# A change to a kernel

A Trainium2 kernel in raw Bass. Each change is traced through the code before it is run; then its result is given, and at the end why.

## The inputs

From the reference program:

~~~python
D_MODEL = 2048
BATCH = 1
SEQ = 256
DEPTH = 1
DEC_BATCH = 1
DEC_SEQ = 32
PAST_LEN = 128
CHUNK = 64
HEAD_DIM = 64
H_A = 12
KV_A = 4
H_IDX = 8
D_IDX = 64
TOPK_MAX = 256
H_B = 10
KV_B = 2
WINDOW = 128
B_PREV = WINDOW // CHUNK
H_C = 10
C_PREV = 8
C_REACH = C_PREV * CHUNK
C_MAX_REL = 256
D_MIX = (H_A + H_B + H_C) * HEAD_DIM
D_FF = 5504
N_BUCKETS = 32
T5_MAX_DIST = 1024
EPS = 1e-6
NEG = -1e30
ATTN_SCALE = HEAD_DIM ** -0.5
IDX_SCALE = (H_IDX * D_IDX) ** -0.5
SPLIT_WIDTHS = (H_A * HEAD_DIM, KV_A * HEAD_DIM, KV_A * HEAD_DIM, H_IDX * D_IDX, D_IDX, H_IDX,
                H_B * HEAD_DIM, KV_B * HEAD_DIM, KV_B * HEAD_DIM,
                H_C * HEAD_DIM, H_C * HEAD_DIM, H_C * HEAD_DIM)
D_IN = sum(SPLIT_WIDTHS)
kernel_name = 'hybrid_streaming_encoder_step'
_drawn_inputs = setup_inputs
def setup_inputs(seed: int = 0) -> dict:
    key = jax.random.key(seed)
    ks = jax.random.split(key, 20)
    nrm = lambda k, shape, s: jax.random.normal(k, shape, jnp.float32) * s
    n_b = min(WINDOW, PAST_LEN)
    n_c = min(C_REACH, PAST_LEN)
    return {
        'x_prompt': nrm(ks[0], (BATCH, SEQ, D_MODEL), 1.0),
        'x_sample': nrm(ks[1], (DEC_BATCH, DEC_SEQ, D_MODEL), 1.0),
        'cache_a_k': nrm(ks[2], (DEPTH, DEC_BATCH, PAST_LEN, KV_A, HEAD_DIM), 1.0),
        'cache_a_v': nrm(ks[3], (DEPTH, DEC_BATCH, PAST_LEN, KV_A, HEAD_DIM), 1.0),
        'cache_a_kidx': nrm(ks[4], (DEPTH, DEC_BATCH, PAST_LEN, D_IDX), 1.0),
        'cache_b_k': nrm(ks[5], (DEPTH, DEC_BATCH, n_b, KV_B, HEAD_DIM), 1.0),
        'cache_b_v': nrm(ks[6], (DEPTH, DEC_BATCH, n_b, KV_B, HEAD_DIM), 1.0),
        'cache_c_k': nrm(ks[7], (DEPTH, DEC_BATCH, n_c, H_C, HEAD_DIM), 1.0),
        'cache_c_v': nrm(ks[8], (DEPTH, DEC_BATCH, n_c, H_C, HEAD_DIM), 1.0),
        'w_in': nrm(ks[9], (DEPTH, D_MODEL, D_IN), D_MODEL ** -0.5),
        'w_out': nrm(ks[10], (DEPTH, D_MIX, D_MODEL), D_MIX ** -0.5),
        'qk_norm': 1.0 + nrm(ks[11], (DEPTH, 6, HEAD_DIM), 0.01),
        'sinks': nrm(ks[12], (DEPTH, H_B), 0.5),
        'c_rel_bias': nrm(ks[13], (DEPTH, 2 * C_MAX_REL + 1, H_C), 0.1),
        't5_rel_bias': nrm(ks[14], (N_BUCKETS, H_A + H_B), 0.1),
        'norm_gains': 1.0 + nrm(ks[15], (DEPTH, 3, D_MODEL), 0.01),
        'w_ffn_gate': nrm(ks[16], (DEPTH, 2, D_MODEL, D_FF), D_MODEL ** -0.5),
        'w_ffn_up': nrm(ks[17], (DEPTH, 2, D_MODEL, D_FF), D_MODEL ** -0.5),
        'w_ffn_down': nrm(ks[18], (DEPTH, 2, D_FF, D_MODEL), D_FF ** -0.5),
    }
def setup_inputs(seed=0):
    import zlib
    import numpy as np
    out = dict(_drawn_inputs(seed))
    spreads = {}
    factors = {'qk_norm': 5.254, 'sinks': 8.0, 'c_rel_bias': 7.729, 't5_rel_bias': 4.903}
    for name, (base, spread) in spreads.items():
        noise = np.random.default_rng([zlib.crc32(name.encode()), seed]).standard_normal(out[name].shape)
        drawn = base * np.exp(spread * noise) if base else spread * noise
        out[name] = __import__('jax').numpy.asarray(drawn.astype(out[name].dtype))
    for name, factor in factors.items():
        out[name] = (out[name] * factor).astype(out[name].dtype)
    return out
~~~

## The kernel

This version passes the check below. Parts that the changes do not touch are left out, as marked.

~~~python
from contextlib import ExitStack
import numpy as np
import concourse.bass as bass
from concourse import mybir
ALU = mybir.AluOpType
ACT = mybir.ActivationFunctionType
AX_X = mybir.AxisListType.X
F32 = mybir.dt.float32
F32R = mybir.dt.float32r
P = 128
HD = 64
CHUNK = 64
H_A, KV_A, H_IDX, H_B, KV_B, H_C = 12, 4, 8, 10, 2, 10
T5_BUCKETS, T5_MAX_DIST, C_MAX_REL = 32, 1024, 256
EPS = 1e-6
NEG = -1e30
# ... lines 17 to 19 left out
VEC = 3 * P
# ... lines 21 to 32 left out
        self.name, self.strips, self.tiles, self.n0, self.ld0 = name, strips, tiles, n0, ld0
        self.more = more
def plan_phases(d_tiles, f_tiles):
    phases, n, ld = [], 0, 0
# ... lines 37 to 42 left out
    for ffn in range(2):
# ... lines 44 to 57 left out
def encoder_step(nc, xp, xs, cak, cav, caki, cbk, cbv, cck, ccv, w_in, w_out, qk_norm, sinks, c_bias, t5_bias,
                 gains, w_gate, w_up, w_down, onehot,
                 yp, ys, pak, pav, paki, pbk, pbv, pck, pcv, sak, sav, saki, sbk, sbv, sck, scv):
    T_P, D = xp.shape[1:]
    T_S = xs.shape[1]
    PAST = cak.shape[2]
    D_IN = w_in.shape[2]
    D_FF = w_gate.shape[3]
    NT = T_P + T_S
    DT, FT = D // P, D_FF // P
# ... lines 68 to 70 left out
    phases = plan_phases(DT, FT)
# ... lines 72 to 86 left out
    with ctx:
        def sb(name, shape, dt=F32, scope=ctx):
            return scope.enter_context(nc.sbuf_tensor(name, shape, dt))
        def sem(name):
            return ctx.enter_context(nc.semaphore(name))
        xT = sb("xT", [P, DT, NT])
        h_hi = sb("h_hi", [P, DT, NT], F32R)
        h_lo = sb("h_lo", [P, DT, NT], F32R)
# ... lines 95 to 97 left out
        with ExitStack() as ffn_scope:
            gu_hi = sb("gu_hi", [P, thirds[0], NT], F32R, ffn_scope)
            gu_lo = sb("gu_lo", [P, thirds[0], NT], F32R, ffn_scope)
        o_hi = sb("o_hi", [P, 16, NT], F32R)
        o_lo = sb("o_lo", [P, 16, NT], F32R)
        ident = sb("ident", [P, P])
        mean_d = sb("mean_d", [P, P])
        mean_hd = sb("mean_hd", [P, P])
        mean_hd2 = sb("mean_hd2", [P, 2])
        eps = sb("eps", [P, 1])
        g_cols = sb("g_cols", [P, 3 * DT])
        qk_cols = sb("qk_cols", [P, 6])
        sink_rows = sb("sink_rows", [P, 2, 5])
        neg_sinks = sb("neg_sinks", [P, 2, 5])
        rstd = sb("rstd", [P, NT])
# ... lines 113 to 118 stand in the diff
        kt_i = sb("kt_i", [P, KEYS])
        kt_c = sb("kt_c", [P, KEYS])
        kc_cache = sb("kc_cache", [P, 5, P])
        v_a = sb("v_a", [P, 4, 2 * P])
        v_b = sb("v_b", [P, 4, P])
        with ExitStack() as scope:
            xrow = sb("xrow", [P, 3, D], F32, scope)
        with ExitStack() as scope:
            g_act = sb("g_act", [P, NT], F32, scope)
            g_sig = sb("g_sig", [P, NT], F32, scope)
            u_act = sb("u_act", [P, NT], F32, scope)
# ... lines 130 to 144 left out
        with ExitStack() as scope:
            flip = sb("flip", [P, P], F32, scope)
# ... lines 147 to 150 left out
            c_rows = sb("c_rows", [P, 3, H_C], F32, scope)
            cache_rows = sb("cache_rows", [P, 9, P], F32, scope)
            vec_t5 = sb("vec_t5", [H_A + H_B, VEC], F32, scope)
            vec_c = sb("vec_c", [H_C, VEC], F32, scope)
# ... lines 155 to 167 left out
        CACHE_TILES = [(cache_rows[:, 0, :], kt_a[:, 0, T_P:T_P + PAST]), (cache_rows[:, 1, :], kt_a[:, 1, T_P:T_P + PAST]),
                       (cache_rows[:, 2, :], kt_i[:, T_P:T_P + PAST]), (cache_rows[:, 3, :], kt_b[:, T_P:T_P + PAST])]
        CACHE_TILES += [(cache_rows[:, 4 + i, :], kc_cache[:, i, :]) for i in range(5)]
        psum = [ctx.enter_context(nc.psum_tensor(f"bank{b}", [P, 512], F32)) for b in range(8)]
        bank_w = psum[0:2]
# ... lines 173 to 175 left out
        bank_m = psum[7]
        vec_dram = nc.dram_tensor("bias_vectors", (H_A + H_B + H_C, VEC), F32, kind="Internal").ap()
# ... lines 178 to 181 left out
        used = sem("strip_multiplied")
        evac = sem("product_read")
# ... lines 184 to 186 left out
        gains_in = sem("gains_loaded")
        small_in = sem("small_inputs_loaded")
        cache_in = sem("cache_rows_loaded")
        vcache_in = sem("v_cache_loaded")
        pool_built = sem("pool_constants_cleared")
        consts = sem("constants_built")
# ... lines 193 to 199 stand in the diff
        hlo_rdy = sem("h_lo_ready")
        rstd_rdy = sem("x_rstd_ready")
        sig_rdy = sem("silu_ready")
        gu_rdy = sem("gated_ready")
        guh_rdy = sem("gated_hi_ready")
        gul_rdy = sem("gated_lo_ready")
        m_done = sem("misc_bank_written")
        m_free = sem("misc_bank_read")
# ... lines 208 to 237 left out
        iacc = sem("index_scores_summed")
        mask_rdy = sem("selection_ready")
        y_tr = sem("y_transposed")
        y_cp = sem("y_copied")
        y_out = [sem("y_stored0"), sem("y_stored1")]
        pe_passed = sem("narrow_product_begins")
# ... lines 244 to 249 stand in the diff
        KEY0 = [0, 0, T_P]
        CONSTS = 3
        def strip_no(ph, j, s):
            return j * 2 + (ph.n0 + s)
        def half_tiles(ph, half):
            return (slice(0, 8), slice(8, ph.tiles))[half ^ (ph.name == "wo")]
        def following(ph, j, s):
            if s == 0:
                return ph, j, 1
            if isinstance(j, int) and j == ph.strips // 2 - 1:
                return (ph.next, 0, 0) if ph.next else None
            return ph, j + 1, 0
        def bodies(eng, ph, body, peel_first=False, strips=2):
# ... lines 263 to 302 left out
        def norm_source(name):
            kt, z, g = {"ka0": (kt_a[:, 0, :], z_prep[:, 0, :], 1), "ka1": (kt_a[:, 1, :], z_prep[:, 1, :], 1),
                        "kb": (kt_b[:, :], z_prep[:, 8, :], 3), "kc": (kt_c[:, :], z_k[:, :], 5)}[name]
            return z, g, [(kt[:, 0:T_P], slice(0, T_P), slice(0, P)), (kt[:, T_P + PAST:KEYS], slice(T_P, NT), slice(0, P))]
        def scale_no(kind, b, p):
            return b + 1 if kind == "cb" else b * 2 + (p - 4)
        def set_squares(b, which):
# ... lines 310 to 315 stand in the diff
        def _(sp):
            sp.dma_start(xrow[0:T_S, 2, :], xs[0]).then_inc(xs_in, 16)
            def load_x(c):
                cols = slice(c * D // 4, (c + 1) * D // 4)
                sp.dma_start(xrow[:, 0:2, cols], xp[0, :, cols].rearrange("(t p) c -> p t c", p=P)).then_inc(x_in[c], 16)
            def pieces(ph, j, s):
                half = [slice(0, 8), slice(8, ph.tiles)]
                m = ph.more
                if ph.name == "up":
                    w = (w_gate if s == 0 else w_up)[0, m["ffn"]].rearrange("(k p) n -> p k n", p=P)
                    col = bass.ds(j * P + m["f0"] * P, P)
                    return [(raw[s][:, k, :], w[:, k, col]) for k in half]
                if ph.name == "down":
                    f0, f1 = m["f0"], m["f0"] + m["size"]
                    w = w_down[0, m["ffn"], f0 * P:f1 * P].rearrange("(k p) n -> p k n", p=P)
# ... lines 331 to 349 left out
            def load(ph, j, s, what=None):
# ... lines 351 to 353 left out
                for dst, src in what or pieces(ph, j, s):
                    sp.dma_start(dst, src).then_inc(ld[s], 16)
            for ph in phases:
                if ph.name in ("up", "down"):
                    first = 1 if ph.n0 == 0 else 0
# ... lines 359 to 416 left out
        def _(pe):
            def products(ph, j, s, rhs, ks, n, first_k, last_k, when=None):
                for k in ks:
# ... lines 420 to 425 left out
                    mm = pe.matmul(out, w_lo[s][:, k, :], hi, start=False, stop=(k == last_k))
                return mm
            def strip(ph, j, s, rhs, when=None, part=(0, None)):
                n = strip_no(ph, j, s)
                a, b = part[0], part[1] or ph.tiles
                if a == 0 and not (isinstance(n, int) and n < 2):
                    pe.wait_ge(evac, n - 1)
                if a < 8:
                    if a == 0:
                        pe.wait_ge(lo_rdy, n * 2 + 1)
                    mm = products(ph, j, s, rhs, range(a, min(b, 8)), n, 0, ph.tiles - 1, when)
                if b > 8:
                    if a <= 8:
                        pe.wait_ge(lo_rdy, n * 2 + 2)
                    mm = products(ph, j, s, rhs, range(max(a, 8), b), n, 0, ph.tiles - 1, when)
                if b == ph.tiles:
                    mm.then_inc(used, 1)
            def h_rhs(k):
                return h_hi[:, k, :], h_lo[:, k, :]
            def gu_rhs(k):
                return gu_hi[:, k, :], gu_lo[:, k, :]
            def o_rhs(k):
                return o_hi[:, k, :], o_lo[:, k, :]
            def misc_begin(m):
                if not (isinstance(m, int) and m == 0):
                    pe.wait_ge(m_free, m)
# ... lines 452 to 457 stand in the diff
                misc_begin(m)
                pe.matmul(bank_m[:, 0:NT], mean_hd[:, :], sq[:, :], start=True, stop=True).then_inc(m_done, 1)
            def set_sums(m, squares_done, keys, pairs):
                pe.wait_ge(set_sq, squares_done)
                misc_begin(m)
                if keys:
                    pe.matmul(bank_m[:, 0:NT], mean_hd[:, :], sq_set[0], start=True, stop=True)
                for p in pairs:
                    for r in range(3):
                        c = NT + scale_col(p, r)
                        mm = pe.matmul(bank_m[0:ROWS[r], c:c + 2], sq_set[1 + p][:, TOK[r]], mean_hd2[:, :], start=True, stop=True)
                mm.then_inc(m_done, 1)
            def turn_rows(m, tile, sample0):
                misc_begin(m)
                for t in range(2):
                    pe.transpose(bank_m[:, t * P:(t + 1) * P], tile[:, t * P:(t + 1) * P], ident[:, :])
                pe.transpose(bank_m[0:T_S, 2 * P:3 * P], tile[:, sample0:sample0 + T_S], ident[:, :]).then_inc(m_done, 1)
            def settled():
                pe.sem_inc(pe_passed, 1)
            def scores(U, r, b, q, kt):
# ... lines 478 to 481 left out
                for c in range(2):
                    half = slice(c * HD, (c + 1) * HD)
                    mm = pe.matmul(bank_s[c][0:ROWS[r], 0:NKEY[r]], q[half, TOK[r]],
                                   kt[half, KEY0[r]:KEY0[r] + NKEY[r]], start=True, stop=True)
                mm.then_inc(qk_done, 1)
            def turn_p(U, r, b):
# ... lines 488 to 493 left out
                for c in range(2):
                    if r < 2:
                        for kc in range(NKEY[r] // P):
                            o = (c * (NKEY[r] // P) + kc) * P
                            mm = pe.transpose(bank_t[b][:, o:o + P], s_buf[b][:, c, kc * P:(kc + 1) * P], ident[:, :])
                    else:
                        pe.transpose(bank_t[b][:, c * P:c * P + m], s_buf[b][0:m, c, 0:P], ident[0:m, 0:m])
                        mm = pe.transpose(bank_t[b][0:T_S, (2 + c) * P:(2 + c) * P + m], s_buf[b][0:m, c, P:P + T_S],
                                          ident[0:m, 0:m])
                mm.then_inc(t_done, 1)
            def out_v(U, r, b, pr, v):
# ... lines 505 to 508 left out
                cols = [slice(c * HD, (c + 1) * HD) for c in range(2)]
# ... lines 510 to 560 left out
            def prep_items(step):
                for it in PREP_ITEMS.get(step, []):
                    if it[0] == "n":
                        head_sum(misc_no[it], norm_no[it])
                    elif it[0] == "v":
                        tile, strips = {"va0": (2, 9), "va1": (3, 10), "vb": (9, 12)}[it[1]]
                        pe.wait_ge(evac, phase["prep"].n0 + strips)
# ... lines 568 to 575 left out
                    elif it[0] == "w":
                        misc_begin(misc_no[it])
                        pe.wait_ge(evac, phase["prep"].n0 + 6)
                        for t, (a, b) in enumerate(((0, P), (P, 2 * P), (2 * P, NT))):
                            mm = pe.transpose(bank_m[0:b - a, t * H_IDX:(t + 1) * H_IDX], zw[:, a:b], ident[0:H_IDX, 0:H_IDX])
                        mm.then_inc(m_done, 1)
                    elif it[0] == "i":
                        u = it[1]
                        r, t = idx_units[u]
                        pe.wait_ge(evac, phase["prep"].n0 + 5)
                        if u >= 2:
                            pe.wait_ge(irelu, u - 1)
                        for c in range(2):
                            half = slice(c * HD, (c + 1) * HD)
                            mm = pe.matmul(psum[2 + u % 2 * 2 + c][0:ROWS[r], 0:NKEY[r]],
                                           z_prep[half, 4 + t, TOK[r]], kt_i[half, KEY0[r]:KEY0[r] + NKEY[r]],
# ... lines 592 to 609 stand in the diff
                b = start_slot(TURNED)
                pe.transpose(b[:, 0:6], qk_rows[:, :], ident[0:6, 0:6]).then_inc(start_tr, 1)
                b = start_slot(TURNED + 1)
                pe.matmul(b[0:H_A + H_B, 0:VEC], t5_rows[:, :], hot[:, :], start=True, stop=True).then_inc(start_tr, 1)
# ... lines 614 to 632 stand in the diff
                    pe.wait_ge(y_cp, k - 1)
                for t in range(2):
                    pe.transpose(bank_t[s][:, t * P:(t + 1) * P], y_t[s][:, t * P:(t + 1) * P], ident[:, :])
                pe.transpose(bank_t[s][0:T_S, 2 * P:3 * P], y_t[s][:, T_P:NT], ident[:, :]).then_inc(y_tr, 1)
            def h_when(index):
                def when(k):
                    pe.wait_ge(hlo_rdy, DT * index + k + 1)
                return when
            gated = 0
            for ph in phases:
                if ph.name == "up":
                    if ph.more["first"]:
                        index = 2 * ph.more["ffn"]
# ... lines 646 to 658 stand in the diff
                elif ph.name == "down":
                    last = ph.tiles - 1
                    def gu_when(k, g=gated, last=last):
                        if k == 0:
                            pe.wait_ge(gul_rdy, g + last)
                        if k == last:
                            pe.wait_ge(gul_rdy, g + last + 1)
                    final = ph.next is None
                    def down_body(j, ph=ph, when=gu_when, final=final):
                        strip(ph, j, 0, gu_rhs, when)
                        if final and not (isinstance(j, int) and j == 0):
# ... lines 670 to 688 left out
                elif ph.name == "cb":
# ... lines 690 to 692 left out
                    def cb_body(i, ph=ph):
                        m = i * MISC_CB + (MISC_CB0 - MISC_CB)
                        pe.wait_ge(evac, i * 4 + ph.n0)
# ... lines 696 to 764 left out
        def _(act):
            act.dma_start(gain_rows[:, :], gains[0].rearrange("g (k p) -> (g k) p", p=P)).then_inc(gains_in, 16)
            def split(at, halves=(0, 1)):
                if at is None:
                    return
                ph, j, s = at
                n = strip_no(ph, j, s)
                if 0 in halves:
                    if ph.name == "wo":
                        act.wait_ge(ld_wo[s], j * (16 * WO_LOADS) + 16 * WO_LOADS)
                    else:
                        act.wait_ge(ld[s], j * 32 + (ph.ld0 * 32 + 32))
                    if halves == (0,) and ph.name == "wo" and j == 1:
                        act.wait_ge(part_used, 1)
                    elif not (isinstance(n, int) and n < 2):
                        act.wait_ge(used, n - 1)
                elif ph.name == "wo" and isinstance(j, int) and j == 1:
                    act.wait_ge(used, n - 1)
                for half in halves:
                    k = half_tiles(ph, half)
                    act.activation(w_hi[s][:, k, :], raw[s][:, k, :], ACT.Copy).then_inc(hi_rdy, 1)
            def h_tile(index, j):
                H = j + DT * index
                act.wait_ge(acc_rdy, H)
                act.activation(sqx[:, :], xT[:, j, :], ACT.Square).then_inc(sqx_rdy, 1)
                h_upper(index, j)
            def h_upper(index, j):
                act.activation(h_hi[:, j, :], xT[:, j, :], ACT.Copy, scale=g_cols[:, bass.ds(j + index * DT, 1)]).then_inc(hhi_rdy, 1)
            def x_norm(index):
                m = [0, 1, MISC_END][index]
                act.wait_ge(m_done, m + 1)
                if index:
                    act.wait_ge(rstd_rdy, index)
                act.activation(sd_x[:, :], bank_m[:, 0:NT], ACT.Sqrt, bias=eps[:, :]).then_inc(m_free, 1)
# ... lines 799 to 857 left out
            def prep_items(step):
                for it in PREP_ITEMS.get(step, []):
# ... lines 860 to 863 left out
                    elif it[0] == "v":
                        v, cols, _, _, _ = v_place(it[1])
# ... lines 866 to 870 left out
                    elif it[0] == "w":
                        act.wait_ge(m_done, misc_no[it] + 1)
                        act.activation(w_tok[:, 0:2, :], bank_m[:, 0:2 * H_IDX].rearrange("p (t c) -> p t c", t=2), ACT.Copy)
                        act.activation(w_tok[0:T_S, 2, :], bank_m[0:T_S, 2 * H_IDX:3 * H_IDX], ACT.Copy).then_inc(m_free, 1)
                    elif it[0] == "i":
                        u = it[1]
                        r, _ = idx_units[u]
# ... lines 878 to 884 left out
            def attention(body, kind, turn, split_half, tiles, sums):
                U = body * 6
                for k in range(8):
                    if k == 0 and kind == "cb":
                        act.wait_ge(v_out, body * 32 + VOUT_PREP * 32)
                        if not (isinstance(body, int) and body == 0):
                            act.wait_ge(pv_done, U)
                        place_v(turn, v_c, slice(0, P))
# ... lines 893 to 897 left out
                        out_hi(U, 0, tiles[0])
                    split_half(k + 1)
                    if k < 6:
                        exps(U, k, kind == "cb" and k >= 3, 1.0 if kind == "cb" else -1.0)
                    if k in sums:
# ... lines 903 to 916 stand in the diff
                    def body(j, ph=ph, F0=F0):
# ... lines 918 to 930 stand in the diff
                elif ph.name == "down" or ph.name == "wo":
                    index = 1 if ph.name == "down" else 2
                    h_after = ph.name == "wo" or (ph.more["last"] and ph.more["ffn"] == 0)
                    final = ph.next is None
                    def store_y(k, s):
                        act.wait_ge(y_tr, k + 1)
                        if not (isinstance(k, int) and k < 2):
                            act.wait_ge(y_out[s], (k - s) * 16)
                        act.activation(y_rows[:, s, 0:2, :], bank_t[s][:, 0:2 * P].rearrange("p (t c) -> p t c", t=2), ACT.Copy)
                        act.activation(y_rows[0:T_S, s, 2, :], bank_t[s][0:T_S, 2 * P:3 * P], ACT.Copy).then_inc(y_cp, 1)
# ... lines 941 to 943 left out
                        act.dma_start(ys[0][:, bass.ds(k * P, P)], y_rows[0:T_S, s, 2, :]).then_inc(y_out[s], 16)
                    def body(j, ph=ph, index=index, h_after=h_after, final=final):
                        for s in range(2):
# ... lines 947 to 959 left out
                            if h_after:
                                act.wait_ge(evac, strip_no(ph, j, s) + 1)
# ... lines 962 to 1005 left out
            for stored in y_out:
                act.wait_ge(stored, DT // 2 * 32)
        @block.vector
        def _(dve):
            steps = [0]
            def link(ins):
                steps[0] += 1
                ins.then_inc(dve_link, 1)
                dve.wait_ge(dve_link, steps[0])
            def split(at, halves=(0, 1)):
                if at is None:
                    return
                ph, j, s = at
                n = strip_no(ph, j, s)
                for half in halves:
                    k = half_tiles(ph, half)
# ... lines 1022 to 1033 stand in the diff
            def x_norm(index, n):
                m = [0, 1, MISC_END][index]
                dve.wait_ge(m_free, m + 1)
                if n:
                    dve.wait_ge(evac, n)
                dve.reciprocal(rstd[:, :], sd_x[:, :]).then_inc(rstd_rdy, 1)
                dve.wait_ge(rstd_rdy, index + 1)
            def read(n, s, dst, rows=slice(0, P), cols=slice(0, NT)):
                dve.wait_ge(used, n + 1)
                return dve.tensor_tensor(dst, bank_w[s][rows, cols], rstd[rows, cols], ALU.mult)
            def finish(name, m, q):
                z, gain, places = norm_source(name)
                dve.wait_ge(m_free, m + 1)
                if not (isinstance(q, int) and q == 0):
                    dve.wait_ge(qk_rdy, q)
                dve.reciprocal(rinv[:, :], sd[:, 0:NT]).then_inc(rinv_rdy, 1)
                dve.wait_ge(rinv_rdy, q + 1)
                for dst, cols, rows in places:
                    ins = dve.scalar_tensor_tensor(dst, z[rows, cols], qk_cols[rows, gain:gain + 1], rinv[rows, cols], ALU.mult, ALU.mult)
                ins.then_inc(qk_rdy, 1)
            def set_inverses(m, b, keys, pairs):
                dve.wait_ge(m_free, m + 1)
                c0, c1 = 4 * pairs[0], 4 * pairs[-1] + 4
                dve.reciprocal(q_scale[:, c0:c1], sd[:, NT + c0:NT + c1])
                c0, c1 = 8 + 2 * pairs[0], 8 + 2 * pairs[-1] + 2
                dve.reciprocal(q_scale[0:T_S, c0:c1], sd[0:T_S, NT + c0:NT + c1]).then_inc(scale_rdy, 1)
                if keys:
                    dve.reciprocal(rinv[:, :], sd[:, 0:NT]).then_inc(kinv_rdy, 1)
# ... lines 1062 to 1065 left out
                    for dst, cols, rows in places:
                        ins = dve.scalar_tensor_tensor(dst, z[rows, cols], qk_cols[rows, gain:gain + 1], rinv[rows, cols], ALU.mult, ALU.mult)
                    ins.then_inc(qk_rdy, 1)
            def smax(kind, body, u):
# ... lines 1070 to 1084 left out
                for c in range(2):
                    x = scale_col(p, r) + c
                    ins = dve.scalar_tensor_tensor(s_buf[b][0:m, c, 0:n], bank_s[c][0:m, 0:n], q_scale[0:m, x:x + 1],
# ... lines 1088 to 1142 left out
            def prep_items(step):
                for it in PREP_ITEMS.get(step, []):
# ... lines 1145 to 1148 left out
                    elif it[0] == "i":
# ... lines 1150 to 1153 left out
                        if u == 0:
                            dve.wait_ge(m_free, misc_no[("w",)] + 1)
                        for c in range(2):
                            w = w_tok[0:m, [1, 0, 2][r], 2 * t + c:2 * t + c + 1]
                            acc = idx_acc[r][0:m, :]
                            if t == 0 and c == 0:
                                ins = dve.tensor_scalar(acc, s_buf[u % 2][0:m, c, 0:n], w, None, ALU.mult)
                            else:
                                dve.wait_ge(iacc, 2 * u + c)
                                ins = dve.scalar_tensor_tensor(acc, s_buf[u % 2][0:m, c, 0:n], w, acc, ALU.mult, ALU.add)
                            ins.then_inc(iacc, 1)
                    elif it[0] == "t":
                        top_keys(*it[1:])
            def top_keys(r, first, last):
                m, n, rounds = ROWS[r], NKEY[r], (K_P if r < 2 else K_S) // 8
                acc = idx_acc[r][0:m, :]
                if first == 0:
                    dve.wait_ge(iacc, 8 * (r + 1))
                    link(dve.tensor_scalar(acc, acc, IDX_SCALE, None, ALU.mult))
                    if r < 2:
                        link(dve.memset(idx_acc[r][0:CHUNK, n - CHUNK:n], NEG))
                for _ in range(first, last):
                    link(dve.max(top8[0:m, :], acc))
# ... lines 1177 to 1210 stand in the diff
            for ph in phases:
                if ph.name == "up":
                    F0 = sum(p.more["size"] for p in phases[:phases.index(ph)] if p.name == "up")
                    def body(j, ph=ph, F0=F0):
# ... lines 1215 to 1230 stand in the diff
                            dve.wait_ge(gul_rdy, F)
                            dve.wait_ge(guh_rdy, F)
                        dve.tensor_tensor(gu[:, :], g_sig[:, :], u_act[:, :], ALU.mult).then_inc(gu_rdy, 1)
# ... lines 1234 to 1241 stand in the diff
                    factor = 0.5 if ph.name == "down" else 1.0
                    h_after = ph.name == "wo" or (ph.more["last"] and ph.more["ffn"] == 0)
                    done = 1 if ph.name == "down" and ph.more["ffn"] == 0 else 2 if ph.name == "wo" else 3
                    dve.wait_ge(hlo_rdy, DT * done)
                    if h_after:
                        dve.wait_ge(m_done, [0, 1, 2][index])
                        link(dve.memset(sumsq[:, :], 0.0))
                    final = ph.next is None
                    def body(j, ph=ph, index=index, factor=factor, h_after=h_after, final=final):
                        for s in range(2):
                            n = strip_no(ph, j, s)
                            tail = ph.name == "wo" and isinstance(j, int) and j == 0
# ... lines 1254 to 1257 left out
                            dve.wait_ge(used, n + 1)
                            dve.wait_ge(evac, n)
# ... lines 1260 to 1262 left out
                            dst = y_t[s][:, :] if final else xT[:, d, :]
                            dve.scalar_tensor_tensor(dst, bank_w[s][:, 0:NT], factor, xT[:, d, :], ALU.mult, ALU.add)\
                               .then_inc(evac, 1)
                            if tail and s == 0:
                                split((ph, 1, 0), (1,))
                            if h_after:
                                dve.wait_ge(evac, n + 1)
# ... lines 1270 to 1274 left out
                elif ph.name == "prep":
                    def body(j, ph=ph):
# ... lines 1277 to 1280 left out
                        read(n, 0, z_prep[:, 4 + j * 2, :]).then_inc(evac, 1)
                        split(following(ph, j, 1))
                        read(n + 1, 1, z_prep[:, 4 + j * 2 + 1, :]).then_inc(evac, 1)
# ... lines 1284 to 1299 left out
                elif ph.name == "cb":
# ... lines 1301 to 1306 left out
                    def body(i, ph=ph):
# ... lines 1308 to 1311 left out
                        def whole(t):
# ... lines 1313 to 1316 left out
                            else:
                                dve.wait_ge(m_done, m + 1)
                            read(n + t, t % 2, zs[t][:, :]).then_inc(evac, 1)
# ... lines 1320 to 1328 left out
                elif ph.name == "a":
                    dve.wait_ge(mask_rdy, 3)
                    def body(i, ph=ph):
# ... lines 1332 to 1334 left out
                        def whole(t):
                            dve.wait_ge(qn_rdy, i * 2 + (9 + t))
                            read(n + t, t, z_q[t][:, :]).then_inc(evac, 1)
# ... lines 1338 to 1347 left out
        def _(pool):
            pool.memset(ident[:, :], 0.0).then_inc(pool_built, 1)
            pool.wait_ge(pool_built, 1)
            pool.memset(flip[:, :], 0.0).then_inc(pool_built, 1)
            pool.wait_ge(pool_built, 2)
            pool.affine_select(out=ident[:, :], in_=ident[:, :], compare_op=ALU.not_equal, fill=1.0, base=0,
                               pattern=[[-1, P]], channel_multiplier=1).then_inc(consts, 1)
            pool.wait_ge(consts, 1)
            pool.affine_select(out=flip[:, :], in_=flip[:, :], compare_op=ALU.not_equal, fill=1.0, base=1 - P,
                               pattern=[[1, P]], channel_multiplier=1).then_inc(consts, 1)
# ... lines 1358 to 1371 stand in the diff
            def windows(first, step, count, apart):
                return bass.AP(vec_dram.tensor, first * VEC, [[step * VEC, count], [1, P], [apart * VEC, 2], [1, T_P]])
            win = {"c": windows(H_A + H_B, 2, 5, 1), "b": windows(H_A, 1, 5, 5),
                   "a0": windows(0, 1, 3, 3), "a1": windows(6, 1, 3, 3)}
            def load_bias(kind, at, p, body):
                if not (isinstance(body, int) and body == 0):
# ... lines 1378 to 1380 left out
                if kind in "bc":
                    pool.wait_ge(bias_ld[p], body * 16 + 16)
                    settled()
                    if kind == "b":
                        pool.memset(bias_rev[p][CHUNK:P, :, T_P - CHUNK:T_P], NEG).then_inc(window_msk, 1)
# ... lines 1386 to 1390 left out
            def place_c_cache(i):
                pool.tensor_copy(kt_c[:, T_P:T_P + PAST], kc_cache[:, i, :]).then_inc(kc_rdy, 1)
# ... lines 1393 to 1396 left out
            def place_q(b, p, n_done, number, gain):
# ... lines 1398 to 1402 left out
                pool.tensor_scalar(q_n[p][:, :], z[:, :], qk_cols[:, gain:gain + 1], ATTN_SCALE, ALU.mult, ALU.mult).then_inc(qn_rdy, 1)
                pool.wait_ge(qn_rdy, b * 2 + (p + 1))
                settled()
            def square(z, which, n_done, number):
                pool.wait_ge(evac, n_done)
                settled()
                pool.tensor_tensor(sq_set[which], z[:, :], z[:, :], ALU.mult).then_inc(set_sq, 1)
                pool.wait_ge(set_sq, number)
                settled()
            def store_v(m, v, cols, prompt, sample, first):
                pool.wait_ge(m_free, m + 1)
                settled()
                pool.dma_start(prompt.rearrange("(t p) c -> p t c", p=P), v[:, first:2, cols]).then_inc(v_out, 16)
                pool.dma_start(sample, v[0:T_S, 3, cols]).then_inc(v_out, 16)
# ... lines 1417 to 1422 left out
            def store_c(m, i):
                cols = bass.ds(i * P, P)
# ... lines 1425 to 1503 left out
~~~

## The check

Each version is built for the chip and then run in the instruction-level simulator with its race detector on. The run must end, and the outputs must be finite and agree with the reference within bounds. A version can fail by a data race, a semaphore race, a deadlock, NaN or inf, wrong values, a read of memory that it has not written, or a refusal by the build. The simulator fills memory that was never written with NaN and refuses most reads of bytes that still belong to an earlier tile.

## Change 1, to the kernel above

~~~diff
--- before.py
+++ after.py
@@ -113,6 +113,11 @@
         sumsq = sb("sumsq", [P, NT])
         sqx = sb("sqx", [P, NT])
         sd_x = sb("sd_x", [P, NT])
+        x_ssq = sb("x_ssq", [P, 3])
+        x_sd = sb("x_sd", [P, 3])
+        x_inv = sb("x_inv", [P, 3])
+        warm = gu_hi[:, 0:2, :].rearrange("p k n -> p (k n)")[:, 0:512]
+        x_square = gu_lo[:, 0:8, :].rearrange("p k n -> p (k n)")[:, 0:D]
         KEYS = T_P + PAST + T_S
         kt_a = sb("kt_a", [P, 2, KEYS])
         kt_b = sb("kt_b", [P, KEYS])
@@ -193,7 +198,11 @@
         start_tr = sem("start_transposed")
         start_cp = sem("start_copied")
         vec_out = sem("bias_vectors_stored")
-        x_sq = sem("first_x_squares_ready")
+        warm_rdy = sem("warm_tile_set")
+        x_cp_act = sem("x_copied_by_scalar")
+        x_sq = sem("first_x_squares_summed")
+        x_sd_rdy = sem("first_x_deviation_ready")
+        g_scaled = sem("first_gate_scaled")
         sqx_rdy = sem("x_squares_ready")
         acc_rdy = sem("x_squares_summed")
         hhi_rdy = sem("h_hi_ready")
@@ -244,6 +253,8 @@
         pool_passed = sem("pool_passed_wait")
         dve_link = sem("vector_step")
         block = ctx.enter_context(nc.Block())
+        bank_start = psum[2:7]
+        TURNED = 1 + DT
         TOK = [slice(P, 2 * P), slice(0, P), slice(T_P, NT)]
         ROWS = [P, P, T_S]
         NKEY = [T_P, P, PAST + T_S]
@@ -310,6 +321,8 @@
             return b * 3 + (which + 1)
         def a_squares(b, p):
             return b * 2 + (5 + p + 1)
+        def copied_by_act(k):
+            return k % 3 == 2
         def scale_col(p, r):
             return 4 * p + 2 * r if r < 2 else 8 + 2 * p
         @block.sync
@@ -452,6 +465,11 @@
             def x_norm(index):
                 pe.wait_ge(acc_rdy, DT * (index + 1))
                 misc_begin([0, 1, MISC_END][index])
+                if index == 0:
+                    for rows, cols in ((P, slice(0, P)), (P, slice(P, T_P)), (T_S, slice(T_P, NT))):
+                        mm = pe.matmul(bank_m[:, cols], mean_d[0:rows, :], sumsq[0:rows, cols], start=True, stop=True)
+                    mm.then_inc(m_done, 1)
+                    return
                 pe.matmul(bank_m[:, 0:NT], mean_d[:, :], sumsq[:, :], start=True, stop=True).then_inc(m_done, 1)
             def head_sum(m, q):
                 pe.wait_ge(sq_rdy, q + 1)
@@ -592,18 +610,23 @@
                                            start=True, stop=True)
                         mm.then_inc(iq_done, 1)
             phase = {p.name: p for p in phases if p.name not in ("up", "down")}
-            bank_start = psum[2:7]
-            TURNED = 1 + DT
             def start_slot(n):
-                if n >= len(bank_start):
-                    pe.wait_ge(start_cp, n - len(bank_start) + 1)
+                last = n - len(bank_start)
+                if last == 0:
+                    pe.wait_ge(start_cp, 1)
+                elif 0 < last < TURNED:
+                    pe.wait_ge(hlo_rdy, last)
                 return bank_start[n % len(bank_start)]
-            def turn_x(k):
+            def turn_x(k, plain):
                 b = start_slot(1 + k)
                 if k % 4 == 0:
                     pe.wait_ge(x_in[k // 4], 16)
                 for t in range(2):
-                    pe.transpose(b[:, t * P:(t + 1) * P], xrow[:, t, k * P:(k + 1) * P], ident[:, :])
+                    src = xrow[:, t, k * P:(k + 1) * P]
+                    if plain:
+                        pe.matmul(b[:, t * P:(t + 1) * P], src, ident[:, :], start=True, stop=True)
+                    else:
+                        pe.transpose(b[:, t * P:(t + 1) * P], src, ident[:, :])
                 pe.transpose(b[:, T_P:NT], xrow[0:T_S, 2, k * P:(k + 1) * P], ident[0:T_S, 0:T_S]).then_inc(start_tr, 1)
             def turn_others():
                 pe.wait_ge(small_in, 16 * 6)
@@ -614,19 +637,24 @@
                 b = start_slot(TURNED + 2)
                 for blk in range(3):
                     c0 = (2 - blk) * P
-                    mm = pe.matmul(b[0:H_C, c0:c0 + P], c_rows[:, blk, :], flip[:, :], start=True, stop=True)
-                mm.then_inc(start_tr, 1)
+                    pe.matmul(b[0:H_C, c0:c0 + P], c_rows[:, blk, :], flip[:, :], start=True, stop=True)
                 pe.wait_ge(cache_in, 16 * 5)
-                for i, (src, _) in enumerate(CACHE_TILES):
-                    b = start_slot(TURNED + 3 + i)
-                    pe.transpose(b[:, 0:P], src, ident[:, :]).then_inc(start_tr, 1)
+                pe.transpose(b[:, 3 * P:4 * P], CACHE_TILES[8][0], ident[:, :]).then_inc(start_tr, 1)
+                for half in range(2):
+                    b = start_slot(TURNED + 3 + half)
+                    for i in range(4):
+                        mm = pe.transpose(b[:, i * P:(i + 1) * P], CACHE_TILES[4 * half + i][0], ident[:, :])
+                    mm.then_inc(start_tr, 1)
+            pe.wait_ge(warm_rdy, 1)
+            for _ in range(9):
+                pe.matmul(bank_m[:, :], warm[:, 0:P], warm, start=True, stop=True)
             pe.wait_ge(consts, CONSTS)
             pe.wait_ge(gains_in, 16)
             pe.transpose(start_slot(0)[:, 0:3 * DT], gain_rows[:, :], ident[0:3 * DT, 0:3 * DT]).then_inc(start_tr, 1)
-            AHEAD = 11
+            AHEAD = 8
             pe.wait_ge(xs_in, 16)
             for k in range(AHEAD):
-                turn_x(k)
+                turn_x(k, True)
             def turn_y(ph, k, s):
                 pe.wait_ge(evac, k + (ph.n0 + 1))
                 if not (isinstance(k, int) and k < 2):
@@ -646,13 +674,15 @@
                         begin = ph.n0 == 0
                         def when(k, index=index, begin=begin):
                             if begin and k + AHEAD < DT:
-                                turn_x(k + AHEAD)
+                                turn_x(k + AHEAD, False)
                             h_when(index)(k)
                         strip(ph, 0, 0, h_rhs, when)
-                        x_norm(index)
+                        if not begin:
+                            x_norm(index)
                         strip(ph, 0, 1, h_rhs)
                         if begin:
                             turn_others()
+                            x_norm(index)
                     with pe.Fori(1 if ph.more["first"] else 0, ph.strips // 2) as j:
                         strip(ph, j, 0, h_rhs)
                         strip(ph, j, 1, h_rhs)
@@ -903,14 +933,24 @@
                         set_deviation(*sums[k])
                 out_hi(U, 1, tiles[1])
             phase = {p.name: p for p in phases if p.name not in ("up", "down")}
-            for j in range(DT):
-                act.wait_ge(start_cp, 2 + j)
-                h_upper(0, j)
-                if j >= 2:
-                    act.wait_ge(acc_rdy, j - 1)
-                act.activation((sqx, sd_x)[j % 2][:, :], xT[:, j, :], ACT.Square).then_inc(x_sq, 1)
-                if j == 6:
-                    split((phases[0], 0, 0))
+            act.wait_ge(start_cp, 1)
+            for k in range(DT):
+                act.wait_ge(start_tr, 2 + k)
+                tile = bank_start[(1 + k) % len(bank_start)][:, 0:NT]
+                act.activation(h_hi[:, k, :], tile, ACT.Copy, scale=g_cols[:, k:k + 1]).then_inc(hhi_rdy, 1)
+                if copied_by_act(k):
+                    act.activation(xT[:, k, :], tile, ACT.Copy).then_inc(x_cp_act, 1)
+                if k in (5, 9):
+                    split((phases[0], 0, 0), (k // 9,))
+            def x_squares(t):
+                rows = (P, P, T_S)[t]
+                if t:
+                    act.wait_ge(x_sq, t)
+                act.activation(x_square[0:rows, :], xrow[0:rows, t, :], ACT.Square, accum_out=x_ssq[0:rows, t:t + 1]).then_inc(x_sq, 1)
+            def x_deviation():
+                act.wait_ge(x_sq, 3)
+                act.activation(x_sd[:, 0:2], x_ssq[:, 0:2], ACT.Sqrt, bias=eps[:, :], scale=1.0 / D)
+                act.activation(x_sd[0:T_S, 2:3], x_ssq[0:T_S, 2:3], ACT.Sqrt, bias=eps[0:T_S, :], scale=1.0 / D).then_inc(x_sd_rdy, 1)
             for ph in phases:
                 if ph.name == "up":
                     F0 = sum(p.more["size"] for p in phases[:phases.index(ph)] if p.name == "up")
@@ -918,13 +958,22 @@
                         F = j + F0
                         n = strip_no(ph, j, 0)
                         split(following(ph, j, 0))
-                        if ph.more["first"] and isinstance(j, int) and j == 0:
+                        begin = isinstance(n, int) and n == 0
+                        if begin:
+                            x_squares(0)
+                            x_squares(1)
+                            split(following(ph, j, 1))
+                            x_squares(2)
+                            x_deviation()
+                            act.wait_ge(g_scaled, 1)
+                        elif ph.more["first"] and isinstance(j, int) and j == 0:
                             x_norm(2 * ph.more["ffn"])
                         act.wait_ge(evac, n + 1)
                         if not (isinstance(F, int) and F == 0):
                             act.wait_ge(gu_rdy, F)
                         act.activation(g_sig[:, :], g_act[:, :], ACT.Silu).then_inc(sig_rdy, 1)
-                        split(following(ph, j, 1))
+                        if not begin:
+                            split(following(ph, j, 1))
                         act.wait_ge(gu_rdy, F + 1)
                         act.activation(gu_hi[:, j, :], gu[:, :], ACT.Copy).then_inc(guh_rdy, 1)
                     bodies(act, ph, body, peel_first=ph.more["first"])
@@ -1022,12 +1071,11 @@
                     dve.wait_ge(hi_rdy, n * 2 + (half + 1))
                     dve.tensor_tensor(w_lo[s][:, k, :], raw[s][:, k, :], w_hi[s][:, k, :].bitcast(F32), ALU.subtract)\
                        .then_inc(lo_rdy, 1)
-            def h_tile(index, j, own_sum=True):
+            def h_tile(index, j):
                 H = j + DT * index
-                if own_sum:
-                    dve.wait_ge(sqx_rdy, H + (1 - DT))
-                    dve.wait_ge(acc_rdy, H)
-                    dve.tensor_tensor(sumsq[:, :], sumsq[:, :], sqx[:, :], ALU.add).then_inc(acc_rdy, 1)
+                dve.wait_ge(sqx_rdy, H + (1 - DT))
+                dve.wait_ge(acc_rdy, H)
+                dve.tensor_tensor(sumsq[:, :], sumsq[:, :], sqx[:, :], ALU.add).then_inc(acc_rdy, 1)
                 dve.wait_ge(hhi_rdy, H + 1)
                 dve.scalar_tensor_tensor(h_lo[:, j, :], xT[:, j, :], g_cols[:, bass.ds(j + index * DT, 1)],
                                          h_hi[:, j, :].bitcast(F32), ALU.mult, ALU.subtract).then_inc(hlo_rdy, 1)
@@ -1177,34 +1225,63 @@
                     link(dve.match_replace(acc, top8[0:m, :], acc, TAKEN))
                 if last == rounds:
                     dve.tensor_scalar(a_mask[r][0:m, :], acc, TAKEN / 2, NEG, ALU.is_gt, ALU.mult).then_inc(mask_rdy, 1)
-            for tile, value in ((sumsq[:, :], 0.0), (mean_d[:, :], 1.0 / D), (eps[:, :], EPS), (mean_hd[:, :], 0.0),
+            dve.memset(warm.bitcast(F32), 1.0).then_inc(warm_rdy, 1)
+            for tile, value in ((mean_d[:, :], 1.0 / D), (eps[:, :], EPS), (mean_hd[:, :], 0.0),
                                 (mean_hd[0:HD, 0:HD], 1.0 / HD), (mean_hd2[:, :], 0.0), (mean_hd2[0:HD, 0:1], 1.0 / HD),
                                 (mean_hd2[HD:P, 1:2], 1.0 / HD)):
                 link(dve.memset(tile, value))
             dve.wait_ge(consts, 2)
             dve.memset(mean_hd[HD:P, HD:P], 1.0 / HD).then_inc(consts, 1)
-            bank_start = psum[2:7]
-            def start_copy(n, dst, src_cols, rows=slice(0, P), last=True):
-                dve.wait_ge(start_tr, n + 1)
-                ins = dve.tensor_copy(dst, bank_start[n % 5][rows, src_cols])
+            def start_copy(turned, dst, src_cols, rows=slice(0, P), last=True):
+                dve.wait_ge(start_tr, turned + 1)
+                ins = dve.tensor_copy(dst, bank_start[turned % len(bank_start)][rows, src_cols])
                 if last:
                     ins.then_inc(start_cp, 1)
             start_copy(0, g_cols[:, :], slice(0, 3 * DT))
-            start_copy(1, xT[:, 0, :], slice(0, NT))
-            for j in range(DT):
-                if j + 1 < DT:
-                    start_copy(2 + j, xT[:, j + 1, :], slice(0, NT))
-                dve.wait_ge(start_cp, 2 + j)
-                h_tile(0, j, own_sum=False)
-                if j == 6:
-                    split((phases[0], 0, 0))
+            dve.wait_ge(start_cp, 1)
+            for k in range(DT):
+                tile = bank_start[(1 + k) % len(bank_start)][:, 0:NT]
+                dve.wait_ge(hhi_rdy, k + 1)
+                if copied_by_act(k):
+                    dve.wait_ge(x_cp_act, k // 3 + 1)
+                else:
+                    dve.tensor_copy(xT[:, k, :], tile)
+                dve.scalar_tensor_tensor(h_lo[:, k, :], tile, g_cols[:, k:k + 1], h_hi[:, k, :].bitcast(F32),
+                                         ALU.mult, ALU.subtract).then_inc(hlo_rdy, 1)
+                if k in (5, 9):
+                    split((phases[0], 0, 0), (k // 9,))
+            def x_inverse():
+                dve.wait_ge(x_sd_rdy, 1)
+                dve.reciprocal(x_inv[:, 0:2], x_sd[:, 0:2])
+                link(dve.reciprocal(x_inv[0:T_S, 2:3], x_sd[0:T_S, 2:3]))
+                for t, (rows, cols) in enumerate(((P, slice(0, P)), (P, slice(P, T_P)), (T_S, slice(T_P, NT)))):
+                    ins = dve.tensor_scalar(sumsq[0:rows, cols], ident[0:rows, 0:rows], x_inv[0:rows, t:t + 1], None, ALU.mult)
+                ins.then_inc(acc_rdy, DT)
+            def first_pair():
+                split((phases[0], 0, 1))
+                dve.wait_ge(used, 1)
+                dve.tensor_copy(sqx[:, :], bank_w[0][:, 0:NT]).then_inc(evac, 1)
+                split((phases[0], 1, 0))
+                x_inverse()
+                dve.wait_ge(used, 2)
+                dve.tensor_copy(sd_x[:, :], bank_w[1][:, 0:NT]).then_inc(evac, 1)
+                place_others()
+                dve.wait_ge(m_done, 1)
+                dve.tensor_scalar(rstd[:, :], bank_m[:, 0:NT], float(D), None, ALU.mult).then_inc(m_free, 1)
+                dve.wait_ge(m_free, 1)
+                dve.wait_ge(evac, 2)
+                dve.tensor_tensor(g_act[:, :], sqx[:, :], rstd[:, :], ALU.mult).then_inc(g_scaled, 1)
+                dve.tensor_tensor(u_act[:, :], sd_x[:, :], rstd[:, :], ALU.mult).then_inc(rstd_rdy, 1)
+                dve.wait_ge(rstd_rdy, 1)
             def place_others():
-                n = 1 + DT
+                n = TURNED
                 start_copy(n, qk_cols[:, :], slice(0, 6))
                 start_copy(n + 1, vec_t5[:, :], slice(0, VEC), slice(0, H_A + H_B))
-                start_copy(n + 2, vec_c[:, :], slice(0, VEC), slice(0, H_C))
-                for i, (_, dst) in enumerate(CACHE_TILES):
-                    start_copy(n + 3 + i, dst, slice(0, P))
+                start_copy(n + 2, vec_c[:, :], slice(0, VEC), slice(0, H_C), last=False)
+                start_copy(n + 2, kc_cache[:, 4, :], slice(3 * P, 4 * P))
+                for i in range(4):
+                    start_copy(n + 3, CACHE_TILES[i][1], slice(i * P, (i + 1) * P), last=i == 3)
+                start_copy(n + 4, kc_cache[:, 0:4, :].rearrange("p t c -> p (t c)"), slice(0, 4 * P))
                 dve.wait_ge(small_in, 16 * 6)
                 link(dve.tensor_scalar(neg_sinks[:, :, :].rearrange("p a b -> p (a b)"), sink_rows[:, :, :].rearrange("p a b -> p (a b)"),
                                        -1.0, None, ALU.mult))
@@ -1215,16 +1292,19 @@
                         F = j + F0
                         n = strip_no(ph, j, 0)
                         later = not (isinstance(F, int) and F == 0)
-                        split(following(ph, j, 0))
-                        if ph.more["first"] and isinstance(j, int) and j == 0:
-                            x_norm(2 * ph.more["ffn"], ph.n0)
-                        if later:
-                            dve.wait_ge(sig_rdy, F)
-                        read(n, 0, g_act[:, :]).then_inc(evac, 1)
-                        split(following(ph, j, 1))
-                        if later:
-                            dve.wait_ge(gu_rdy, F)
-                        read(n + 1, 1, u_act[:, :]).then_inc(evac, 1)
+                        if isinstance(n, int) and n == 0:
+                            first_pair()
+                        else:
+                            split(following(ph, j, 0))
+                            if ph.more["first"] and isinstance(j, int) and j == 0:
+                                x_norm(2 * ph.more["ffn"], ph.n0)
+                            if later:
+                                dve.wait_ge(sig_rdy, F)
+                            read(n, 0, g_act[:, :]).then_inc(evac, 1)
+                            split(following(ph, j, 1))
+                            if later:
+                                dve.wait_ge(gu_rdy, F)
+                            read(n + 1, 1, u_act[:, :]).then_inc(evac, 1)
                         dve.wait_ge(evac, n + 2)
                         dve.wait_ge(sig_rdy, F + 1)
                         if later:
@@ -1234,8 +1314,6 @@
                         dve.wait_ge(gu_rdy, F + 1)
                         dve.wait_ge(guh_rdy, F + 1)
                         dve.tensor_tensor(gu_lo[:, j, :], gu[:, :], gu_hi[:, j, :].bitcast(F32), ALU.subtract).then_inc(gul_rdy, 1)
-                        if isinstance(n, int) and n == 0:
-                            place_others()
                     bodies(dve, ph, body, peel_first=ph.more["first"])
                 elif ph.name in ("down", "wo"):
                     index = 1 if ph.name == "down" else 2
@@ -1358,14 +1436,10 @@
             pool.wait_ge(consts, 2)
             def settled():
                 pool.sem_inc(pool_passed, 1)
-            for j in range(DT):
-                pool.wait_ge(x_sq, j + 1)
-                if j:
-                    pool.wait_ge(acc_rdy, j)
-                pool.tensor_tensor(sumsq[:, :], sumsq[:, :], (sqx, sd_x)[j % 2][:, :], ALU.add).then_inc(acc_rdy, 1)
+            pool.wait_ge(hlo_rdy, DT)
             for src, dst in ((cbk, sbk), (cbv, sbv), (cck, sck), (ccv, scv)):
                 pool.dma_start(dst[0, 0, 0:P - T_S], src[0, 0, T_S:P]).then_inc(misc_out, 16)
-            pool.wait_ge(start_cp, 1 + DT + 3)
+            pool.wait_ge(start_cp, 1 + 3)
             pool.dma_start(vec_dram[0:H_A + H_B, :], vec_t5[:, :]).then_inc(vec_out, 16)
             pool.dma_start(vec_dram[H_A + H_B:H_A + H_B + H_C, :], vec_c[:, :]).then_inc(vec_out, 16)
             pool.wait_ge(vec_out, 32)
~~~

### Trace

1. Hunks in order.
   - New `x_ssq`, `x_sd`, `x_inv` [P,3]; views `warm` (gu_hi) and `x_square` (gu_lo).
   - Semaphores `warm_rdy`, `x_cp_act`, `x_sd_rdy`, `g_scaled`; `x_sq` redefined; `bank_start` = psum[2:7] and `TURNED` = 17 shared.
   - PE `x_norm(0)` multiplies `sumsq` in three column blocks.
   - PE `start_slot` waits on `hlo_rdy`; the first `turn_x` calls are plain matmuls; cache tiles are packed four to a bank; nine warm matmuls go to bank_m; `AHEAD` is 8; `x_norm` follows `turn_others`.
   - ACT reads x tiles straight from PSUM; row sums of squares; `g_scaled` wait.
   - DVE start loop, `x_inverse`, `first_pair`, `place_others` renumbered and moved earlier.
   - Pool's sum loop is replaced by `hlo_rdy`; its `start_cp` wait becomes 4.

2. Views. `x_square` needs 2048 of 8·288 = 2304 elements, and `warm` 512 of 576. Both lie in F32R tensors. Does anything else touch those bytes early? `gu_hi[:, j, :]` is written after `gu_rdy`, and `gu_lo` after `guh_rdy`; both follow strip products on PE, hence the warm matmuls, since the Trainium skill's TensorE page says MATMULs complete in program order. ACT's three squares precede its first `guh_rdy`. `warm` is written through `warm.bitcast(F32)` with 1.0 and read as F32R on PE. The value is exact; the Trainium skill does not say whether the build wants a rounding producer. That remains a small doubt about the build, not about the order, which `warm_rdy` gives.

3. Start slots. Slot n reuses slot n−5. n=5: `start_cp` ≥ 1, the gain columns copied. n=6: `hlo_rdy` ≥ 1, tile 0 last read by DVE. n=16: `hlo_rdy` ≥ 11, tile 10. n=21: last=16 < 17, `hlo_rdy` ≥ 16, tile 15. Does ACT still read a bank when DVE signals? For k%3==2 ACT reads twice, and DVE waits `x_cp_act` ≥ k//3+1 (k=2 gives 1, k=14 gives 5) before its own read; otherwise DVE waits `hhi_rdy` k+1, after ACT's only read. So ACT and DVE never share a bank at once.

4. Can PE stall with eight tiles ahead? n=8 needs hlo 3; tiles 0 to 2 are already turned. Strip 0 then waits `lo_rdy` 1, given after DVE k=5; tile 5 is among the eight. The printed callback turns tile 8 at product 0 (hlo 4) and tile 15 at product 7 (slot 16, hlo 11; tile 10 was turned at product 2). `lo_rdy` 2 comes after k=9; tile 9 was turned at product 1. ACT's halves at k=5 and 9 are k//9 = 0 and 1, in the same order as DVE's. No cycle.

5. The first pair. ACT: split n=1, squares 0 and 1, split n=2 (waits `used` ≥ 1), square 2, deviation, then `g_scaled`. DVE: split n=1, `used` 1, copy to `sqx`, evac 1, split n=2 (hi_rdy 5 and 6), `x_sd_rdy`, `acc_rdy` += 16, `used` 2, copy to `sd_x`, evac 2, `place_others`, `m_done` 1. PE: strip 0, strip 1 (no evac wait because n<2), `turn_others`, `x_norm(0)` on acc_rdy ≥ 16. ACT's split n=2 precedes its `g_scaled` wait, so DVE is not held behind it. It runs through.

6. Is `xrow` overwritten while ACT squares it? Its scope closes, and `g_act`, `g_sig`, `u_act` may take the same bytes. `first_pair` parks the products in `sqx` and `sd_x`; `g_act` is written only after `m_done` 1, which follows acc_rdy, `x_sd_rdy` and all three squares. `place_others` also follows `x_sd_rdy`. Loads are complete for ACT: it waited `start_tr` ≥ 17, and PE had waited each `x_in` and `xs_in`. What the omitted allocations overlay cannot be totalled, but these printed writers are ordered.

7. Values. ssq per token, sqrt(ssq/2048 + eps), reciprocal, diagonal via `ident`; `mean_d` holds 1/2048, so bank_m holds inv/2048 in every row and `float(D)` restores it. For samples only rows 0:32 of `x_ssq`, `x_sd`, `x_inv` and `sumsq` are used, and the matmul contracts `[0:rows]`. No unwritten row is read. The accumulator output gives each sum. Same-engine results: `link` separates the reciprocals from the scalar reads; `m_free` 1 is waited before `rstd` is read, and evac 2 before `sqx` and `sd_x`.

8. Counters. `start_tr`: 1+16, then 18, 19, 20, 21, 22; `start_copy` waits 18 through 22. `start_cp`: 1, then 2 (qk), 3 (t5), 4 (c and cache 8), 5, 6. Pool's ≥ 4 therefore covers `vec_t5` and `vec_c`. Bank 19 holds 384 columns plus 128, exactly 512. Cache tiles 0 to 3 go to slot 20, and 4 to 7 to slot 21 as kc_cache 0 to 3. `m_free` reaches 1 from DVE instead of ACT; the next misc product waits for it, so later increments are ordered.

9. Reuse of `sd_x` and `sqx` by ACT later: `x_norm(1)` waits `rstd_rdy` ≥ 1, which sits on the `u_act` product, DVE's last read of `sd_x`. `sqx` was read before `g_scaled`, which ACT waited. `g_act` reaches Silu only after `g_scaled`. `sumsq` is cleared after m_done ≥ 1 in the down phase. All closed.

10. Operand legality. DVE's `scalar_tensor_tensor` has one PSUM tensor, matching the one-PSUM-input limit of the Trainium skill's PSUM page. Each plain-matmul output is 128 columns in one bank, and none of these groups accumulates, so clearing written bits harms nothing. `then_inc(acc_rdy, DT)` raises a compute semaphore by 16 where the Trainium skill's quick reference speaks of 1; no printed line shows it refused, so a residual build risk stays.

11. Forecast: the riskiest new access is ACT's late read of `xrow` beside the gated buffers; it is closed by `act.wait_ge(x_sq, 3)` feeding `x_sd_rdy` ahead of every printed reuse. The F32R view and the increment of 16 leave some doubt about the build. A pass is expected.

Verdict before the run: it passes the check (chance of passing: 77 in 100).

### Result

The version passed the check.

## Why change 1 passed

A near version failed with a data race:

~~~text
PsumBankConflict: PSUM bank conflict (core 0): Activation READ(bank3) and the earlier DVE READ(bank3) both use PSUM bank 3, partitions 0-31, and nothing orders them: the earlier instruction is DVE instruction #11 and engine Activation is only synchronized with DVE instructions through #10.
Prior Instruction I-6865 : DVE TensorCopy wait:S[start_transposed]>=2 out=[dt.float32@xT_set:[[4608, 128], [1, 288]]] in=[dt.float32@bank3_set:[[512, 128], [1, 288]]] 
[cut]
~~~

From that version to this one (the hunks that bear on the fault; 4 others are left out):

~~~diff
--- before.py
+++ after.py
@@ -1241,9 +1241,10 @@
             dve.wait_ge(start_cp, 1)
             for k in range(DT):
-                dve.wait_ge(start_tr, 2 + k)
                 tile = bank_start[(1 + k) % len(bank_start)][:, 0:NT]
-                if not copied_by_act(k):
+                dve.wait_ge(hhi_rdy, k + 1)
+                if copied_by_act(k):
+                    dve.wait_ge(x_cp_act, k // 3 + 1)
+                else:
                     dve.tensor_copy(xT[:, k, :], tile)
-                dve.wait_ge(hhi_rdy, k + 1)
                 dve.scalar_tensor_tensor(h_lo[:, k, :], tile, g_cols[:, k:k + 1], h_hi[:, k, :].bitcast(F32),
                                          ALU.mult, ALU.subtract).then_inc(hlo_rdy, 1)
~~~

The easiest place to break is a start bank with two readers. After `start_tr` reaches 2 + k, ACT reads the tile for `h_hi` (and for `xT` when k % 3 == 2), and DVE reads it for `h_lo` and the other `xT` tiles. Reads alone are enough: the Trainium skill's PSUM page says a ScalarE read with a VectorE read on one bank and quadrant raises a collision, and the message reports just that.

The near version let DVE wait `start_tr` 2 + k, the same event ACT waits for, and issue `dve.tensor_copy(xT[:, k, :], tile)` at once. The message's wait `start_transposed` >= 2 and bank3 (slot 1) fit k = 0. Counting DVE's printed instructions, #10 is the gain copy, whose `start_cp` ACT had waited, and #11 is this copy. The ACT reader is likely its k = 0 `h_hi` read.

Here `dve.wait_ge(hhi_rdy, k + 1)` comes before any DVE read, and `dve.wait_ge(x_cp_act, k // 3 + 1)` covers ACT's second read. ACT's next read of bank3 is tile 5, slot 6, which PE turns only after `hlo_rdy` 1, DVE's last read of tile 0.

The trace in hindsight. The "Bank 19" of step 8 is slot 19, which lies in `psum[6]`. Step 3 decided it: it asked whether ACT still reads a bank when DVE signals, and closed it with `hhi_rdy` k+1 and `x_cp_act` k//3+1 (1 at k = 2, 5 at k = 14), the same bank sharing on which the near version failed. Step 11 named the `xrow` squares as riskiest instead. The pass settles two doubts about the build: the F32R `warm` view written through a bitcast, and `then_inc(acc_rdy, DT)` with 16. It says nothing of either on a chip, not run. Step 6 leaves the overlay of the omitted allocations open, and step 4 relies on the omitted place where `when` is called.

To carry over. When a change lets ACT and DVE both read a PSUM tile that PE has just written, check that one reader waits on the other's completion, since a shared wait on PE leaves two reads of one bank unordered.
